# A change to a kernel

A Trainium2 kernel in raw Bass. Each change is traced through the code before it is run; then its result is given, and at the end why.

## The inputs

From the reference program:

~~~python
D_MODEL = 1024
BATCH = 1
SEQ = 512
DEPTH = 1
HEAD_DIM = 64
SCALE = HEAD_DIM ** -0.5
EPS = 1e-6
NEG = -1e30
DIL_PAIRS = ((128, 1), (512, 4), (2048, 16))
N_DIL_GROUPS = len(DIL_PAIRS)
HEADS_A = 8
WIDTH_A = N_DIL_GROUPS * HEADS_A * HEAD_DIM
OUT_A = HEADS_A * HEAD_DIM
ROT_DIM_A = HEAD_DIM // 4
THETA_PARTIAL = 500000.0
HEADS_B_Q = 8
HEADS_B_KV = 2
WIDTH_B_Q = HEADS_B_Q * HEAD_DIM
WIDTH_B_KV = HEADS_B_KV * HEAD_DIM
OUT_B = WIDTH_B_Q
Q_BLOCK = 128
GRID_W = 64
THETA_AXIAL = 10000.0
N_BRANCHES = 2
IN_COLS = 3 * WIDTH_A + WIDTH_B_Q + 2 * WIDTH_B_KV + N_BRANCHES * D_MODEL
N_EXPERTS = 32
TOP_K = 4
D_FF = 1024
SWIGLU_LIMIT = 7.0
SWIGLU_ALPHA = 1.702
EXPERT_BLOCK = 128
DEPTH_2 = 2
CHUNK = 64
NEG_INF = -1e30
N_BRANCH = 3
BR_WIDTH = 512
SGU_BLOCK = 128
SGU_GROUPS = 8
SGU_GROUP_DIM = BR_WIDTH // SGU_GROUPS
MLA_HEADS = 8
MLA_NOPE = 64
MLA_ROPE = 32
MLA_V = 64
MLA_QK = MLA_NOPE + MLA_ROPE
MLA_Q_RANK = 256
MLA_KV_RANK = 128
ROPE_BASE = 10000.0
def setup_inputs(seed=0):
    out = dict(first_inputs(seed))
    for name, value in second_inputs(seed + 1).items():
        if name != "x":
            out[name + "_2"] = value
    return out
def setup_inputs(seed=0):
    import zlib
    import numpy as np
    out = dict(_drawn_inputs(seed))
    spreads = {}
    factors = {'b_gate': 6.055,
     'kn_a': 4.745,
     'qn_b': 3.036,
     'b_gate_up': 3.193,
     'b_down': 3.562,
     'sgu_ln_b_2': 5.314,
     'mla_q_norm_g_2': 5.081,
     'mla_kv_norm_g_2': 3.425}
    for name, (base, spread) in spreads.items():
        noise = np.random.default_rng([zlib.crc32(name.encode()), seed]).standard_normal(out[name].shape)
        drawn = base * np.exp(spread * noise) if base else spread * noise
        out[name] = __import__('jax').numpy.asarray(drawn.astype(out[name].dtype))
    for name, factor in factors.items():
        out[name] = (out[name] * factor).astype(out[name].dtype)
    return out
~~~

## The kernel

This version passes the check below. Parts that the changes do not touch are left out, as marked.

~~~python
from contextlib import ExitStack
import numpy as np
import concourse.bass as bass
from concourse import mybir
P = 128
S = 512
TT = S // P
D = 1024
E = 64
EPS = 1e-6
NEG = -1e30
ATT_SCALE = E ** -0.5
DILATIONS = ((128, 1), (512, 4), (2048, 16))
GRID_W = 64
NE, TOPK = 32, 4
# ... lines 16 to 57 left out
    parts = [
        ("ident", np.eye(P)), ("ropeA_c", tiled(ca)), ("ropeA_s", tiled(sa)),
        ("ropeB_c", tiled(np.concatenate([rc, cc], 1))), ("ropeB_s", tiled(np.concatenate([rs, cs], 1))),
        ("ropeM_c", tiled(cm)), ("ropeM_s", tiled(sm)),
        ("chunk_mask", np.concatenate([np.zeros((P, S - P)), chunk], 1)), ("zeros", np.zeros((P, S))),
        ("before", (r[:, None] < r[None, :]) * 1.0), ("ones", np.ones((P, P))),
# ... lines 64 to 69 left out
class At(dict):
    def of(self, name):
        return self.get(name, 0)
    def step(self, by, times=1):
        for k, v in by.items():
            self[k] = self.of(k) + times * v
    def inside(self, i, by):
        c = At(self)
        for k, v in by.items():
            c[k] = self.of(k) + i * v
        return c
def build(nc, A, out):
    ctx = ExitStack()
    with ctx:
        consts = constant_parts()
        AR = ctx.enter_context(nc.sbuf_tensor("arena", [P, 53200], F32))
        PS = ctx.enter_context(nc.psum_tensor("banks", [P, 8, 512], F32))
        H2D = nc.dram_tensor("h2_rows", [S, D], F32, kind="Internal").ap()
        YD = nc.dram_tensor("expert_rows", [S * TOPK, D], F32, kind="Internal").ap()
        X, HT, W, CON = 0, 4096, 8192, 12288
        off = CON
        CO = {}
# ... lines 92 to 95 left out
        GAINS = off
        off += 512
        MASKA = off
        MW = TT * WIDE
        off += MW // 2
        SC = off
# ... lines 102 to 104 left out
        GROW = SM + 1024
        BIG = GROW + 1536
        LB = BIG + 6144
        POST = MASKA
        def v(o, n, p=P, p0=0):
            return AR[p0:p0 + p, o:o + n]
        def v2(o, a, b, p=P, p0=0):
            return AR[p0:p0 + p, o:o + a * b].rearrange("p (a b) -> p a b", a=a)
# ... lines 113 to 118 left out
        hT = v2(HT, 8, S)
        Wh = [v2(W, 4, 512), v2(W + 2048, 4, 512)]
# ... lines 121 to 133 left out
        SEM = {n: ctx.enter_context(nc.semaphore(n)) for n in names}
# ... lines 135 to 138 left out
        def up(count):
            return count + BASE
# ... lines 141 to 143 left out
        V, AC, G, PE = nc.vector, nc.scalar, nc.gpsimd, nc.tensor
# ... lines 145 to 156 left out
        class Stage:
            def __init__(self, counts, sp=None, pe=None, act=None, dve=None, pool=None, lead=None, fenced=True):
                self.counts = counts
                self.fenced = fenced
                self.lead = lead
                self.of_sp, self.of_pe, self.of_act, self.of_dve, self.of_pool = sp, pe, act, dve, pool
            def done(self, c):
                c.step(self.counts)
            def sp(self, sp, c):
                if self.fenced:
                    c["fence"] = c.of("fence") + 1
                if self.of_sp:
                    self.of_sp(sp, c)
                self.done(c)
            def pe(self, pe, c):
                if self.fenced:
                    fence("pe", pe, c)
                if self.of_pe:
                    self.of_pe(pe, c)
                self.done(c)
            def act(self, act, c):
                if self.fenced:
                    fence("act", act, c)
                if self.of_act:
                    self.of_act(act, c)
                self.done(c)
            def dve(self, dve, c):
                if self.fenced:
                    fence("dve", dve, c)
                if self.of_dve:
                    self.of_dve(dve, c)
                self.done(c)
            def pool(self, pool, c):
                if self.fenced:
                    fence("pool", pool, c)
                if self.of_pool:
                    self.of_pool(pool, c)
                self.done(c)
        def tr_pe(pe, c, k, ins):
            n = c.of("tr") + k
            pe.wait_ge(SEM["tr_free"], up(n - 3))
            apart(pe, n - 3)
            for q, a in enumerate(ins):
                m = 1
                for s_ in a.shape[1:]:
                    m *= s_
                last = PE.transpose(PS[0:m, 4 + k % 4, q * P:q * P + a.shape[0]], a, ident)
            last.then_inc(SEM["tr"], 1)
        def tr_out(eng, who, c, k, dst, cnt, m=P):
            eng.wait_ge(SEM["tr"], up(c.of("tr") + k + 1))
# ... lines 207 to 214 left out
        def dense_sp(sp, c, k, src, plain=0, quartered=0, done=None):
            D_, F = c.of("D") + plain, c.of("F") + quartered
            M = c.of("M") + (plain if done is None else done)
            for h in range(2):
                dst, s_ = src(h)
                if h == 0:
                    sp.wait_ge(SEM["w0_free"], up(D_))
                    sp.wait_ge(SEM["mixed_w"], up(4 * F - 1))
                    sp.wait_ge(SEM["part_mm"], up(7 * F - 6))
                else:
                    sp.wait_ge(SEM["mm"], up(4 * M))
                    sp.wait_ge(SEM["mixed_w"], up(4 * F))
                    sp.wait_ge(SEM["part_mm"], up(7 * F - 2))
                sp.dma_start(dst, s_).then_inc(SEM["w0_in" if h == 0 else "w1_in"], 16)
        def dense_pe(pe, c, k, lhsT, kt, ncols, before=None, moving=None, early=None):
            T, L = c.of("T") + k, c.of("L") + k
            for h in range(2):
                pe.wait_ge(SEM["w0_in" if h == 0 else "w1_in"], 16 * L + 16)
                for tt in range(TT):
                    if h == 0:
                        pe.wait_ge(SEM["ev"], up(4 * T + tt - 3))
                        if tt == 0:
                            pe.wait_ge(SEM["part_out"], up(4 * c.of("F")))
# ... lines 238 to 241 left out
                    if kt == 1:
                        hc = ncols // 2
                        last = PE.matmul(PS[:, tt, h * hc:(h + 1) * hc], lhsT(0, tt), Wh[h][:, 0, 0:hc],
                                         start=True, stop=True)
                    else:
                        for q in range(kt // 2):
                            kk = h * (kt // 2) + q
                            if moving:
                                last = PE.matmul(PS[:, tt], Wh[h][:, q, tt * P:(tt + 1) * P], moving(kk),
                                                 start=(kk == 0), stop=(kk == kt - 1))
                            else:
                                last = PE.matmul(PS[:, tt, 0:ncols], lhsT(kk, tt), Wh[h][:, q, 0:ncols],
                                                 start=(kk == 0), stop=(kk == kt - 1))
                    if h == 1:
                        last.then_inc(SEM["mm"], 1)
# ... lines 257 to 274 stand in the diff
                for name, x, y, op in (("S1", "A21", "A22", ALU.add), ("S2", "S1", "A11", ALU.subtract),
                                       ("S4", "A12", "S2", ALU.subtract), ("S3", "A11", "A21", ALU.subtract)):
                    V.tensor_tensor(self.a(name), self.a(x), self.a(y), op).then_inc(SEM["mixed_h"], 1)
                    V.drain()
            def mix(self, dve, c, f, n=512, some=(0, 1, 2, 3)):
                L, F, w = c.of("L") + f, c.of("F") + f, n // 2
# ... lines 281 to 288 stand in the diff
                T, L, F, w = c.of("T") + k, c.of("L") + f, c.of("F") + f, n // 2
                width = 256 if across else w
                def product(i, x, y, bank, first, last_of=True):
# ... lines 292 to 311 stand in the diff
                pe.wait_ge(SEM["mixed_h"], up(4 * self.made + 1))
                pe.wait_ge(SEM["ev"], up(4 * T - 1))
                product(2, "S1", "T1", 2, True, False)
                pe.wait_ge(SEM["mixed_w"], up(4 * F + 2))
                pe.wait_ge(SEM["mixed_h"], up(4 * self.made + 2))
                pe.wait_ge(SEM["part_out"], up(4 * F + 1))
                product(3, "S2", "T2", 0, False, False)
                pe.wait_ge(SEM["mixed_h"], up(4 * self.made + 3))
                pe.wait_ge(SEM["part_out"], up(4 * F + 2))
                product(4, "S4", "B22", 2, False)
                pe.wait_ge(SEM["mixed_w"], up(4 * F + 3))
                pe.wait_ge(SEM["mixed_h"], up(4 * self.made + 4))
                pe.wait_ge(SEM["part_out"], up(4 * F + 3))
                product(5, "S3", "T3", 0, False)
                pe.wait_ge(SEM["mixed_w"], up(4 * F + 4))
                pe.wait_ge(SEM["ev"], up(4 * T))
                product(6, "A22", "T4", 3, True)
            def act(self, act, c, k, f, i, n=512, across=False):
                T, F, w = c.of("T") + k, c.of("F") + f, 256 if across else n // 2
                bank, after, read = ((0, 1, 3), (2, 3, 1), (0, 4, 2), (0, 6, 0))[i]
                act.wait_ge(SEM["part_mm"], up(7 * F + after))
                act.wait_ge(SEM["ev"], up(4 * T - read))
                AC.activation(v(self.parts[i], 2 * w), PS[:, bank, 0:2 * w], ACT.Copy).then_inc(SEM["part_out"], 1)
            def dve(self, dve, c, k, f, i, dst, n=512, across=False):
                F, w = c.of("F") + f, 256 if across else n // 2
                row, col = ((0, 0), (0, 1), (1, 1), (1, 0))[i]
                if across:
                    row, col = col, row
                to = dst[:, 2 * row:2 * row + 2, w * col:w * col + w]
                def of(bank):
                    return PS[:, bank, 0:2 * w].rearrange("p (t x) -> p t x", t=2)
                bank, after, put = ((1, 2, 1), (2, 5, 3), (None, 6, 4), (3, 7, 4))[i]
                dve.wait_ge(SEM["part_mm"], up(7 * F + after))
# ... lines 345 to 350 stand in the diff
            return 4 * (c.of("M") + k) + tt + 1
        def rows(ap2d, kt, h, c0, ncols):
            src = ap2d.rearrange("(k p) n -> p k n", p=P)[:, h * (kt // 2):(h + 1) * (kt // 2), bass.ds(c0, ncols)]
            return Wh[h][:, 0:kt // 2, 0:ncols], src
        NORM = {"norm_sq": 4, "norm_ms": 4, "norm_sd": 4, "norm_h": 4, "grow": 1, "tr": 8}
        class Norm:
            def __init__(self, gain, hb_at, wait_x):
                self.gain, self.wait_x = gain, wait_x
                self.hb_at = hb_at
                self.ss, self.sd = v(SM + 56, 4), v(SM + 60, 4)
            def hb(self, c):
                return v2(self.hb_at(c), TT, D)
            def back(self, c):
                return c.inside(-1, NORM)
            def lead(self, sp, c):
                sp.dma_start(v(GROW, D), self.gain(c).partition_broadcast(P)).then_inc(SEM["grow_in"], 16)
# ... lines 367 to 375 left out
            def mean(self, dve, c, tt):
                dve.wait_ge(SEM["norm_sq"], up(c.of("norm_sq") + tt + 1))
                m = self.ss[:, tt:tt + 1]
                V.tensor_scalar(m, m, 1.0 / D, EPS, ALU.mult, ALU.add).then_inc(SEM["norm_ms"], 1)
            def scale(self, dve, c, tt):
# ... lines 381 to 386 left out
                V.scalar_tensor_tensor(self.hb(c)[:, tt], x3[:, tt], sd, v(GROW, D), ALU.mult, ALU.mult).then_inc(SEM["norm_h"], 1)
# ... lines 388 to 391 left out
            def turn_ahead(self, pe, c):
                def begin():
                    self.turn(pe, c, 0)
                    self.turn(pe, c, 1)
                    pe.wait_ge(SEM["tr_free"], up(c.of("tr") + 2))
                return {"begin": begin, (0, 1): lambda: pe.wait_ge(SEM["tr_free"], up(c.of("tr") + 4)),
                        (1, 0): lambda: self.turn(pe, c, 2), (1, 1): lambda: self.turn(pe, c, 3)}
        def first_norm():
            def act_(act, c):
# ... lines 401 to 407 left out
            def dve_(dve, c):
# ... lines 409 to 413 left out
            def pe_(pe, c):
# ... lines 415 to 418 left out
        def rotate(dst, src, tc, ts, nh, nb, half, paired=False):
# ... lines 420 to 431 left out
            if paired:
                def by(a):
                    return a.rearrange("p (s a) e -> p s a e", s=2)
                to = dst.rearrange("p (a s) e -> p s a e", s=2)
                return V.tensor_tensor(to, by(cu), by(cv3), ALU.add)
            return V.tensor_tensor(dst, cu, cv3, ALU.add)
        def qk_tile(k, cfg, prev, next_n=512):
# ... lines 439 to 444 left out
            def pe_(pe, c):
# ... lines 446 to 450 left out
                if late:
                    hooks = {(5, 0): turn(0), (6, 0): turn(1)}
                elif prev:
                    hooks = {(2, 0): turn(0), (2, 1): turn(1), (5, 0): turn(2), (6, 0): turn(3)}
                else:
                    hooks = norm_mix.turn_ahead(pe, norm_mix.back(c))
                Q1.pe(pe, c, k, k, n, hooks=hooks)
            def act_(act, c):
# ... lines 459 to 495 left out
            def dve_(dve, c):
# ... lines 497 to 546 left out
        QKC = {"tr": 4, "T": 1, "F": 1, "L": 1, "qk_sq": 4, "qk_ms": 4, "qk_sd": 4, "qk_ready": 4, "tile": 1}
        PARTS2 = [GAINS, MASKA + 1024, GROW + 1024, CO["ropeB_c"]]
# ... lines 549 to 615 left out
        def attention(a):
# ... lines 617 to 643 left out
            def pe_(pe, c):
# ... lines 645 to 663 left out
                def filling(steps):
                    for n in steps:
                        t, kk = n // 8, n % 8
# ... lines 667 to 670 left out
                        last = PE.matmul(PS[:, 7], fill["still"](fill["tiles"][t], kk), fill["moving"](fill["tiles"][t], kk),
                                         start=(kk == 0), stop=(kk == 7))
# ... lines 673 to 697 left out
            def act_(act, c):
# ... lines 699 to 719 left out
            def dve_(dve, c):
# ... lines 721 to 799 left out
        def transpose_stage(items):
# ... lines 801 to 811 left out
            def pe_(pe, c):
                for k, tt, q, src, dst in units():
                    tr_pe(pe, c, k, [src[:, tt, (4 * q + a) * P:(4 * q + a + 1) * P] for a in range(4)])
            def dve_(dve, c):
                for k, tt, q, src, dst in units():
                    if k % 2 == 1:
                        dve.wait_ge(SEM["tr_free"], up(c.of("tr") + k))
                        apart(dve, c.of("tr") + k)
                        tr_out(dve, "dve", c, k, place(dst, q, tt), 4)
            def act2(act, c):
                for k, tt, q, src, dst in units():
                    if k % 2 == 0:
                        act.wait_ge(SEM["tr_free"], up(c.of("tr") + k))
# ... lines 825 to 840 stand in the diff
                dense_sp(sp, c0, 0, gate_weights(c0, 0, over))
            def branch_weights(sp, c0, n, b):
                src = w_branch(c0, b).rearrange("(k p) n -> p k n", p=P)
                for h in range(2):
                    sp.dma_start(wb(n, b, h), src[:, 2 * h:2 * h + 2, n * 512:n * 512 + 512]).then_inc(SEM[f"wb{h}_in"], 16)
            def sp_(sp, c0):
# ... lines 847 to 868 stand in the diff
                        if h == 0:
                            pe.wait_ge(SEM["ev"], up(4 * T + tt - 3))
# ... lines 871 to 877 stand in the diff
            def pe_(pe, c0):
# ... lines 879 to 900 stand in the diff
                            continue
# ... lines 902 to 919 stand in the diff
                if nbr == 2:
                    Q(c0).mix(dve, c0, 0, some=(0, 1))
                    Q(c0).sums_dve(dve)
                    Q(c0).mix(dve, c0, 0, some=(2, 3))
                else:
# ... lines 925 to 963 stand in the diff
        def out_products(mT, turn_last, w_out):
            def lead(sp, c0):
                dense_sp(sp, c0, 0, lambda h: rows(w_out(c0), 8, h, 0, 512))
            def sp_(sp, c0):
                dense_sp(sp, c0, 1, lambda h: rows(w_out(c0), 8, h, 512, 512), plain=1)
            def pe_(pe, c0):
                def copied(tt):
                    pe.wait_ge(SEM["tr_free"], up(c0.of("tr")))
                for n in range(0, 2):
                    if n == 0:
                        pe.wait_ge(SEM["tr_free"], up(c0.of("tr") - 4))
                    dense_pe(pe, c0.inside(n, {"T": 1, "L": 1}), 0, lambda kk, tt: mT[:, kk, tt * P:(tt + 1) * P], 8, 512,
                             None if n else copied, early=None if n else lambda tt: turn_last(pe, c0, tt))
            return lead, sp_, pe_
        def out_stage(mT, turn_last, w_out):
            lead, sp0, pe0 = out_products(mT, turn_last, w_out)
            def sp_(sp, c):
                sp0(sp, c)
                sp.wait_ge(SEM["mm"], up(made(c, 1, TT - 1)))
# ... lines 983 to 987 left out
            def dve_(dve, c0):
                dve.wait_ge(SEM["x_nat"], 16)
                for n in range(0, 2):
                    for tt in range(TT):
                        dve.wait_ge(SEM["mm"], up(made(c0, n, tt)))
                        xs = v(X + tt * D + n * 512, 512)
                        V.tensor_tensor(xs, xs, PS[:, tt], ALU.add).then_inc(SEM["ev"], 1)
# ... lines 995 to 997 left out
            def act_(act, c):
# ... lines 999 to 1004 left out
            def pe_(pe, c):
                pe0(pe, c)
                def logits(tt):
                    pe.wait_ge(SEM["tr_free"], up(c.of("tr") + 2 * tt + 2))
                    for k in range(8):
                        last = PE.matmul(PS[:, tt, 0:NE], hT[:, k, tt * P:(tt + 1) * P],
                                         v2(WR, 8, NE)[:, k], start=(k == 0), stop=(k == 7))
                    last.then_inc(SEM["logit_mm"], 1)
# ... lines 1013 to 1015 left out
                pe.wait_ge(SEM["ev"], up(unit(c, 1, 0)))
# ... lines 1017 to 1024 left out
        GATES, GT, BT = R + 2560, R + 2624, R + 3200
        WR = R + 3712
        TAB = QST
        FOUND = TAB + 224 + NE * LPE
        KINDS, KEYS, PLACES = FOUND + 9, TAB + 512, TAB + 768
        XG, XT, AT_, Y_, GS_, US_, SG_ = HT, HT + 1024, HT + 2048, W, W + 1024, W + 1536, W + 2048
        LISTS = LPE * NE
        BD = MASKA
        ALLR, ALLT, TOK = W + 2640, W + 2640 + LPE * NE, W + 2600
        BE, BCOL, FEW, NBLK = SM + 64, SM + 128, SM + 192, SM + 256
        def weights_in(sp, u, of):
            to, src = (v(BIG + 4096 * u, 4096), of(A["w_up"], u)) if u < 4 else (v(BIG + 2048 * (u + 4), 2048), of(A["w_down"], u - 4))
# ... lines 1037 to 1047 left out
        def router_stage():
# ... lines 1049 to 1051 left out
            NOM = R + 1952
            M = v2(NOM + NE, TT, NE)
# ... lines 1054 to 1063 left out
            gates = v2(GATES, TT, 4)
            def lead(sp, c):
# ... lines 1066 to 1069 left out
            def pe_(pe, c):
# ... lines 1071 to 1073 left out
                for q in range(3):
                    last = PE.matmul(PS[:, 1, 64 + NE * q:160], v(CO["ones"], P), v(NOM + NE, 96 - NE * q), start=False, stop=True,
                                     skip_group_check=True)
# ... lines 1077 to 1104 left out
            def act_(act, c):
# ... lines 1106 to 1109 left out
            def dve_(dve, c):
# ... lines 1111 to 1269 left out
        def part(q, k):
            return 4 * (q // 2) + 2 * (k // 4) + q % 2
# ... lines 1272 to 1275 left out
        def expert_stage():
# ... lines 1277 to 1390 left out
            def act_(act, c):
# ... lines 1392 to 1430 left out
            def dve_(dve, c):
# ... lines 1432 to 1438 left out
                with dve.Fori(0, nb) as j:
                    e = entry(dve, BE, j, NE - 1)
                    here = entry(dve, BCOL, j, LISTS - 1)
                    after = entry(dve, BCOL, j + 2, LISTS - 1)
# ... lines 1443 to 1469 left out
            def pool_(pool, c):
# ... lines 1471 to 1478 left out
                def scatter(n):
# ... lines 1480 to 1483 left out
                    G.indirect_dma_start(out=YD, out_offset=bass.IndirectOffsetOnAxis(ap=rsc.bitcast(U32), axis=0),
                                         in_=y, in_offset=None,
                                         bounds_check=S * TOPK - 1, oob_is_err=False).then_inc(SEM["scattered"], 16)
# ... lines 1487 to 1502 left out
        def combine_stage():
            def sp_(sp, c):
# ... lines 1505 to 1508 left out
            def dve_(dve, c):
# ... lines 1510 to 1522 left out
            def act_(act, c):
# ... lines 1524 to 1527 left out
                        norm_pre.copy(act, c, tt - 1)
                norm_pre.copy(act, c, TT - 1)
            return Stage(NORM, sp=sp_, dve=dve_, act=act_)
        def output_stage():
            def sp_(sp, c):
                for tt in range(TT):
                    sp.wait_ge(SEM["x_done"], up(8 + tt + 1))
                    sp.dma_start(out[0, tt * P:(tt + 1) * P], x3[:, tt]).then_inc(SEM["x_out"], 16)
                sp.wait_ge(SEM["x_out"], 64)
            return Stage({}, sp=sp_)
        YA, YB, YC = BIG, BIG + 2048, BIG + 4096
        def wl(name):
# ... lines 1540 to 1546 stand in the diff
            def sp_(sp, c, some=None):
                for k in some or range(1, len(cols)):
                    dense_sp(sp, c, k0 + k, lambda h: rows(w2(c), 8, h, *cols[k]), quartered=k)
            def pe_(pe, c):
                for k, (c0, n) in enumerate(cols):
                    q2(c).pe(pe, c, k, k, n, k in across, norm_pre.turn_ahead(pe, norm_pre.back(c)) if normed and k == 0 else {})
            def act_(act, c, k, *parts):
                for i in parts:
                    q2(c).act(act, c, k, k, i, cols[k][1], k in across)
            def dve_(dve, c, k, dst, *parts):
                for i in parts:
                    q2(c).dve(dve, c, k, k, i, dst, cols[k][1], k in across)
                    if i == 3 and k + 1 < len(cols):
                        q2(c).mix(dve, c, k + 1, cols[k + 1][1])
            return lead, sp_, pe_, act_, dve_
        def sgu_stage():
            U, Vv, Z, WS, SCR, ROW = (LB + o for o in (0, 2048, 4096, 6144, 7168, 9216))
            lead, sp0, pe0, act0, dve0 = fast_hT(0, [(0, 512), (512, 512), (1024, 512)], normed=True)
            st = v(SM, 16)
            def sp_(sp, c):
                sp.wait_ge(SEM["norm_h"], up(c.of("norm_h")))
                l = c.of("layer")
                sp.dma_start(v(POST, D), A["post_g_2"][bass.ds(l, 1)].rearrange("o w -> (o w)").partition_broadcast(P)).then_inc(
# ... lines 1570 to 1572 left out
                sp.dma_start(v2(WS, 8, P), A["sgu_w_T"][bass.ds(l, 1)].rearrange("o s g t -> s (o g) t")).then_inc(SEM["ws_in"], 16)
                sp.dma_start(v(ROW, 1024), A["sgu_ln"][bass.ds(l, 1)].rearrange("o w -> (o w)").partition_broadcast(P)).then_inc(SEM["ws_in"], 16)
                sp.dma_start(v(SM + 32, 8), A["sgu_b_T"][bass.ds(l, 1)].rearrange("o t g -> t (o g)")).then_inc(SEM["ws_in"], 16)
                sp0(sp, c)
            def pe_(pe, c):
# ... lines 1578 to 1584 left out
            def act_(act, c):
# ... lines 1586 to 1588 left out
                for tt in range(TT):
                    act.wait_ge(SEM["ev"], up(unit(c, 1, 1 if tt < 2 else 3)))
# ... lines 1591 to 1600 left out
                for tt in range(TT):
                    if tt == 2:
                        act0(act, c, 2, 3)
                    act.wait_ge(SEM["ev"], up(unit(c, 2, 1 if tt < 2 else 3)))
                    last = AC.activation(v(YA + 512 * tt, 512), v(Z + 512 * tt, 512), ACT.Sigmoid)
                last.then_inc(SEM["z_sig"], 1)
            def dve_(dve, c):
# ... lines 1608 to 1656 left out
        def latent_stages():
            lead, sp0, pe0, act0, dve0 = fast_hT(0, [(1536, 416), (1952, 512)], across=(1,))
# ... lines 1659 to 1662 left out
            def sp_(sp, c):
# ... lines 1664 to 1669 left out
            def act_(act, c):
# ... lines 1671 to 1692 left out
            def dve_(dve, c):
# ... lines 1694 to 1720 left out
            def pe_(pe, c):
# ... lines 1722 to 1785 left out
            turned = Stage({"tr": 16}, pe=pe3, act=copy3("act", 0), dve=copy3("dve", 1))
# ... lines 1787 to 1810 left out
        def early_gate(tt):
            return LB + (6656, 7680, 6144, 7168)[tt]
        def chunk_stages():
            c0s = 1952 + 512
            lead, sp0, pe_, act0, dve0 = fast_hT(0, [(c0s, 512), (c0s + 512, 512), (c0s + 1024, 512)], across=(0, 1))
            def sp_(sp, c):
# ... lines 1817 to 1825 left out
            def act_(act, c):
# ... lines 1827 to 1832 left out
            def dve_(dve, c):
# ... lines 1834 to 1877 left out
            gate_fill = {"tiles": (0, 1, 2, 3), "units": ((0, 3), (4, 7), (8, 11), (12, 15)), "counts": {"fw": 2},
                         "ready": lambda pe, c: pe.wait_ge(SEM["fill_w"], 16 * c.of("fw") + 32),
                         "still": lambda t, kk: hT[:, kk, t * P:(t + 1) * P], "moving": lambda t, kk: v(GATE_W + 512 * kk, 512),
                         "out_sem": "sig_in", "out_count": lambda c: c.of("sig"), "ready_out": lambda dve, c: None,
# ... lines 1882 to 1887 left out
        def out_post_stage(mT, turn_last, w_out, YO):
            lead, products_sp, pe_ = out_products(mT, turn_last, w_out)
# ... lines 1890 to 1892 left out
            def sp_(sp, c):
                products_sp(sp, c)
            def act_(act, c):
                more = c.of("layer") == 0
                for n in range(2):
                    for tt in range(TT):
                        act.wait_ge(SEM["mm"], up(made(c, n, tt)))
# ... lines 1900 to 1911 left out
            def dve_(dve, c):
                more = c.of("layer") == 0
                dve.wait_ge(SEM["post_in"], 16 * c.of("layer") + 16)
                for n in range(2):
                    for tt in range(TT):
                        s_ = st[:, tt:tt + 1]
                        dve.wait_ge(SEM["post_sq"], up(c.of("post_sq") + 4 * n + tt + 1))
                        if n:
                            V.tensor_tensor(s_, sq[:, tt:tt + 1], sq[:, 4 + tt:5 + tt], ALU.add)
                            V.drain()
                            V.tensor_scalar(s_, s_, 1.0 / D, EPS, ALU.mult, ALU.add).then_inc(SEM["post_ms"], 1)
                        V.tensor_tensor(yo[:, tt, n * 512:(n + 1) * 512], PS[:, tt], v(POST + 512 * n, 512), ALU.mult).then_inc(SEM["ev"], 1)
# ... lines 1924 to 1930 left out
                                norm_pre.scale(dve, c, tt)
            return Stage({"T": 2, "L": 2, "M": 2, "D": 2, "post_sq": 8, "post_ms": 4, "post_sd": 4, **NORM}, sp=sp_, pe=pe_, act=act_, dve=dve_, lead=lead, fenced=False)
        load = constants()
        norm_mix = Norm(lambda c: A["norm_mix_g"], lambda c: BIG, lambda act, c, tt: act.wait_ge(SEM[f"x{tt}_in"], 16))
        norm_ffn = Norm(lambda c: A["norm_ffn_g"], lambda c: BIG, lambda act, c, tt: act.wait_ge(SEM["ev"], up(unit(c, 1, tt))))
        norm_pre = Norm(lambda c: A["pre_g_2"][bass.ds(c.of("grow") - 2, 1)].rearrange("o w -> (o w)"),
                        lambda c: BIG,
                        lambda act, c, tt: act.wait_ge(SEM["x_done"], up(4 * (c.of("grow") - 2) + tt + 1)))
        mixed = first_norm()
        heads_1 = project_first()
        dilated, grouped = attention_first()
# ... lines 1942 to 1948 stand in the diff
        combine = combine_stage()
        gating = sgu_stage()
        latents, raised, turn_latent, latent_attention = latent_stages()
        heads_2, chunk_attention = chunk_stages()
        YT = [v2(LB, 4, S), v2(YB, 4, S), v2(YC, 4, S)]
# ... lines 1954 to 1960 stand in the diff
        for st in (gating, latents, raised, turn_latent, latent_attention, heads_2,
                   chunk_attention, turn_2, merge_2, out_2):
            for k, n in st.counts.items():
                per_layer[k] = per_layer.get(k, 0) + n
            per_layer["fence"] = per_layer.get("fence", 0) + st.fenced
        block = ctx.enter_context(nc.Block())
        @block.sync
        def _(sp):
            c = At()
            load.sp(sp, c)
            mixed.sp(sp, c)
            heads_1.sp(sp, c)
            merge_1.lead(sp, c)
# ... lines 1974 to 2142 left out
    A = {k: nc.dram_tensor(f"in_{k}", a.shape, mybir.dt.from_np(a.dtype), kind="ExternalInput").ap() for k, a in m.items()}
# ... lines 2144 to 2147 left out
~~~

## The check

Each version is built for the chip and then run in the instruction-level simulator with its race detector on. The run must end, and the outputs must be finite and agree with the reference within bounds. A version can fail by a data race, a semaphore race, a deadlock, NaN or inf, wrong values, a read of memory that it has not written, or a refusal by the build. The simulator fills memory that was never written with NaN and refuses most reads of bytes that still belong to an earlier tile.

## Change 1, to the kernel above

~~~diff
--- before.py
+++ after.py
@@ -257,18 +257,22 @@
                 if h == 0:
                     last.then_inc(SEM["w0_free"], 1)
         class Quarters:
-            def __init__(self, sums, diffs, parts, made):
-                self.sums, self.diffs, self.parts, self.made = sums, diffs, parts, made
+            def __init__(self, sums, diffs, parts, made, still=None, weights=None, arrived=("w0_in", "w1_in"), behind=1):
+                self.sums, self.parts, self.made = sums, parts, made
+                self.diffs = diffs if isinstance(diffs, list) else [diffs + 1024 * i for i in range(4)]
+                self.still, self.weights, self.arrived, self.behind = hT if still is None else still, weights or Wh, arrived, behind
+                self.depth = self.weights[0].shape[1]
             def a(self, name):
+                d = self.depth
                 if name[0] == "S":
-                    return v2(self.sums[int(name[1]) - 1], 4, 256)
+                    return v2(self.sums[int(name[1]) - 1], d, 256)
                 th, kh = int(name[1]) - 1, int(name[2]) - 1
-                return hT[:, 4 * kh:4 * kh + 4, 256 * th:256 * th + 256]
+                return self.still[:, d * kh:d * kh + d, 256 * th:256 * th + 256]
             def b(self, name, w):
                 if name[0] == "T":
-                    return v2(self.diffs + 1024 * (int(name[1]) - 1), 4, w)
+                    return v2(self.diffs[int(name[1]) - 1], self.depth, w)
                 h, right = int(name[1]) - 1, int(name[2]) - 1
-                return Wh[h][:, :, w * right:w * right + w]
+                return self.weights[h][:, :, w * right:w * right + w]
             def part(self, i, w):
                 return v2(self.parts[i], 2, w)
             def sums_dve(self, dve):
@@ -281,8 +285,8 @@
                 for i in some:
                     name, x, y, last_use = (("T1", "B12", "B11", 3), ("T2", "B22", "T1", 4),
                                             ("T3", "B22", "B12", 6), ("T4", "B21", "T2", 7))[i]
-                    dve.wait_ge(SEM["w0_in" if i == 0 else "w1_in"], 16 * L + 16)
-                    dve.wait_ge(SEM["part_mm"], up(7 * (F - 1) + last_use))
+                    dve.wait_ge(SEM[self.arrived[0 if i == 0 else 1]], 16 * L + 16)
+                    dve.wait_ge(SEM["part_mm"], up(7 * (F - self.behind) + last_use))
                     V.tensor_tensor(self.b(name, w), self.b(x, w), self.b(y, w), ALU.subtract).then_inc(SEM["mixed_w"], 1)
                     V.drain()
             def pe(self, pe, c, k, f, n=512, across=False, hooks={}):
@@ -292,20 +296,20 @@
                     for t in range(2):
                         if (i, t) in hooks:
                             hooks[i, t]()
-                        for kk in range(4):
+                        for kk in range(self.depth):
                             one, other = self.a(x)[:, kk], self.b(y, w)[:, kk]
                             if across:
                                 one, other = other, one
                             last = PE.matmul(PS[:, bank, t * width:(t + 1) * width], one[:, t * P:(t + 1) * P], other,
-                                             start=(first and t == 0 and kk == 0), stop=(t == 1 and kk == 3), skip_group_check=not first)
+                                             start=(first and t == 0 and kk == 0), stop=(t == 1 and kk == self.depth - 1), skip_group_check=not first)
                     last.then_inc(SEM["part_mm"], 1)
                 if "begin" in hooks:
                     hooks["begin"]()
-                pe.wait_ge(SEM["w0_in"], 16 * L + 16)
+                pe.wait_ge(SEM[self.arrived[0]], 16 * L + 16)
                 pe.wait_ge(SEM["part_out"], up(4 * F))
                 pe.wait_ge(SEM["ev"], up(4 * T - 3))
                 product(0, "A11", "B11", 0, True, False)
-                pe.wait_ge(SEM["w1_in"], 16 * L + 16)
+                pe.wait_ge(SEM[self.arrived[1]], 16 * L + 16)
                 pe.wait_ge(SEM["ev"], up(4 * T - 2))
                 product(1, "A12", "B21", 1, True)
                 pe.wait_ge(SEM["mixed_w"], up(4 * F + 1))
@@ -345,6 +349,23 @@
                 dve.wait_ge(SEM["part_out"], up(4 * F + put))
                 one = self.part(1, w) if bank is None else of(bank)
                 V.tensor_tensor(to, one, self.part((0, 2, 3, 3)[i], w), ALU.add).then_inc(SEM["ev"], 1)
+            def gated(self, dve, c, i, gates, merged, begun):
+                F = c.of("F")
+                row, col = ((0, 0), (0, 1), (1, 1), (1, 0))[i]
+                bank, after, put = ((1, 2, 1), (2, 5, 3), (None, 6, 4), (3, 7, 4))[i]
+                other, to = ((None, 0), (None, 2), (3, 1), (None, 3))[i]
+                g, m = (a[:, 2 * row:2 * row + 2, 256 * col:256 * col + 256] for a in (gates, merged))
+                dve.wait_ge(SEM["part_mm"], up(7 * F + after))
+                dve.wait_ge(SEM["part_out"], up(4 * F + put))
+                one = self.part(other, 256) if bank is None else PS[:, bank].rearrange("p (t x) -> p t x", t=2)
+                V.tensor_tensor(self.part(to, 256), one, self.part(to, 256), ALU.add)
+                V.drain()
+                V.tensor_tensor(g if begun else m, g, self.part(to, 256), ALU.mult).then_inc(SEM["ev"], 1)
+                if begun:
+                    V.drain()
+                    V.tensor_tensor(m, m, g, ALU.add)
+                if i % 2:
+                    V.drain().then_inc(SEM["applied"], 2)
         def unit(c, k, tt):
             return 4 * (c.of("T") + k) + tt + 1
         def made(c, k, tt):
@@ -825,16 +846,23 @@
                         apart(act, c.of("tr") + k)
                         tr_out(act, "act", c, k, place(dst, q, tt), 4)
             return Stage({"tr": total}, pe=pe_, act=act2, dve=dve_)
-        def merge_stage(base, WB, GS, nbr, yT, w_branch, w_gate, gate_bias, gb_at, Q, early=None):
+        def merge_stage(base, WB, GS, nbr, yT, w_branch, w_gate, gate_bias, gb_at, Q, QB_, early=None):
             merged = v2(base, TT, D)
             over = 1 if early else 0
-            KC = {"T": 2 * nbr - over, "M": nbr, "F": nbr - over, "L": nbr - over, "B": nbr, "sig": 4 * nbr}
+            all_gates = 2 * nbr - over
+            def at(c0, n, b, branch):
+                g = n * nbr + b - over
+                c = At(c0)
+                c["T"] = c0.of("T") + over + 2 * g + branch
+                c["F"] = c0.of("F") + 2 * g + branch
+                c["L"] = c0.of("B") + n * nbr + b if branch else c0.of("L") + g
+                c["sig"] = c0.of("sig") + 4 * (n * nbr + b)
+                return c
             def wb(n, b, h):
                 return v2((GS if over and not n + b else WB) + 1024 * h, 2, 512)
-            def of_gates(n, b):
-                return b if n else b - over
-            def gate_at(n, b, tt):
-                return GS + 512 * tt if n or b >= over else early(tt)
+            WBs = [v2(WB + 1024 * h, 2, 512) for h in range(2)]
+            def branch_of(c0, n, b):
+                return QB_(c0, n * nbr + b - over, yT[b], WBs)
             def gate_weights(c0, n, b):
                 return lambda h: rows(w_gate[0](c0), 8, h, n * 512 + w_gate[1] + b * D, 512)
             def lead(sp, c0):
@@ -847,22 +875,22 @@
                 sp_after(sp, c0)
                 sp.dma_start(v(gb_at, nbr * D), gate_bias(c0).partition_broadcast(P)).then_inc(SEM["gb_in"], 16)
                 for n in range(0, 2):
-                    c = c0.inside(n, KC)
                     for b in range(nbr):
-                        if n or b > over:
-                            dense_sp(sp, c, b, gate_weights(c0, n, b), quartered=of_gates(n, b), done=-n * nbr)
-                        if n or b >= over:
-                            sp.wait_ge(SEM["mm"], up(4 * (c.of("M") + b)))
+                        g = n * nbr + b - over
+                        if g > 0:
+                            dense_sp(sp, c0, g, gate_weights(c0, n, b), quartered=2 * g - 1, done=0)
+                            sp.wait_ge(SEM["part_mm"], up(7 * (c0.of("F") + 2 * g)))
+                        if g >= 0:
                             branch_weights(sp, c0, n, b)
-            merged_3, turned = merged, v2(base + 4096, 8, S)
+            turned = v2(base + 4096, 8, S)
             def place(n, tt):
                 d4 = turned[:, 4 * n:4 * n + 4]
                 return d4[:, :, tt * P:(tt + 1) * P]
             def turn(pe, c0, n, tt):
-                pe.wait_ge(SEM["applied"], up(c0.inside(n, KC).of("sig") + 4 * (nbr - 1) + tt + 1))
-                tr_pe(pe, c0, 4 * n + tt, [merged_3[:, tt, (4 * n + a) * P:(4 * n + a + 1) * P] for a in range(4)])
-            def branch(pe, c, n, b):
-                T, F, B = c.of("T") + b + of_gates(n, b) + 1, c.of("F") + of_gates(n, b) + 1, c.of("B") + b
+                pe.wait_ge(SEM["applied"], up(c0.of("sig") + 4 * (n * nbr + nbr - 1) + tt + 1))
+                tr_pe(pe, c0, 4 * n + tt, [merged[:, tt, (4 * n + a) * P:(4 * n + a + 1) * P] for a in range(4)])
+            def whole_branch(pe, c0):
+                T, F, B = c0.of("T"), c0.of("F"), c0.of("B")
                 for h in range(2):
                     pe.wait_ge(SEM[f"wb{h}_in"], 16 * B + 16)
                     for tt in range(TT):
@@ -871,7 +899,7 @@
                             if tt == 0:
                                 pe.wait_ge(SEM["part_out"], up(4 * F))
                         for q in range(2):
-                            last = PE.matmul(PS[:, tt], yT[b][:, 2 * h + q, tt * P:(tt + 1) * P], wb(n, b, h)[:, q],
+                            last = PE.matmul(PS[:, tt], yT[0][:, 2 * h + q, tt * P:(tt + 1) * P], wb(0, 0, h)[:, q],
                                              start=(h + q == 0), stop=(h + q == 2))
                         if h == 1:
                             last.then_inc(SEM["mm"], 1)
@@ -879,22 +907,21 @@
                 def ahead(tt):
                     return lambda: turn(pe, c0, 0, tt)
                 for n in range(0, 2):
-                    c = c0.inside(n, KC)
                     for b in range(nbr):
                         hooks = {(2, 0): ahead(0), (2, 1): ahead(1), (4, 0): ahead(2), (4, 1): ahead(3)} if n and not b else {}
                         if n or b >= over:
-                            Q(c).pe(pe, c, b + of_gates(n, b), of_gates(n, b), hooks=hooks)
-                        branch(pe, c, n, b)
+                            Q(c0).pe(pe, at(c0, n, b, 0), 0, 0, hooks=hooks)
+                            branch_of(c0, n, b).pe(pe, at(c0, n, b, 1), 0, 0)
+                        else:
+                            whole_branch(pe, c0)
             def act_(act, c0):
                 for n in range(0, 2):
-                    c = c0.inside(n, KC)
                     for b in range(nbr):
+                        c, cb = at(c0, n, b, 0), at(c0, n, b, 1)
                         def sig(tt):
-                            act.wait_ge(SEM["sig_in"], up(c.of("sig") + 4 * b + tt + 1))
-                            g = v(gate_at(n, b, tt), 512)
+                            act.wait_ge(SEM["sig_in"], up(c.of("sig") + tt + 1))
+                            g = v(GS + 512 * tt if n or b >= over else early(tt), 512)
                             AC.activation(g, g, ACT.Sigmoid).then_inc(SEM["sig_out"], 1)
-                        def part(i):
-                            Q(c).act(act, c, b + of_gates(n, b), of_gates(n, b), i)
                         if not n and b < over:
                             for tt in range(TT):
                                 sig(tt)
@@ -902,18 +929,23 @@
                         def back(tt):
                             if n and not b:
                                 tr_out(act, "act", c0, tt, place(0, tt), 4)
-                        part(0)
-                        part(1)
+                        gates, branch = Q(c0), branch_of(c0, n, b)
+                        gates.act(act, c, 0, 0, 0)
+                        gates.act(act, c, 0, 0, 1)
                         back(0)
                         back(1)
-                        part(2)
+                        gates.act(act, c, 0, 0, 2)
                         back(2)
                         back(3)
                         sig(0)
                         sig(1)
-                        part(3)
+                        gates.act(act, c, 0, 0, 3)
+                        branch.act(act, cb, 0, 0, 0)
                         sig(2)
                         sig(3)
+                        branch.act(act, cb, 0, 0, 1)
+                        branch.act(act, cb, 0, 0, 2)
+                        branch.act(act, cb, 0, 0, 3)
                 for tt in range(TT):
                     tr_out(act, "act", c0, 4 + tt, place(1, tt), 4)
             def dve_(dve, c0):
@@ -925,39 +957,37 @@
                     Q(c0).mix(dve, c0, 0)
                 dve.wait_ge(SEM["gb_in"], 16 * c0.of("gb") + 16)
                 for n in range(0, 2):
-                    c = c0.inside(n, KC)
                     for b in range(nbr):
-                        def result(i):
-                            Q(c).dve(dve, c, b + of_gates(n, b), of_gates(n, b), i, v2(GS, TT, 512))
+                        c, cb = at(c0, n, b, 0), at(c0, n, b, 1)
+                        gates, branch = Q(c0), branch_of(c0, n, b)
+                        if not n and b < over:
+                            for tt in range(TT):
+                                dve.wait_ge(SEM["sig_out"], up(c.of("sig") + tt + 1))
+                                dve.wait_ge(SEM["mm"], up(made(c0, 0, tt)))
+                                V.tensor_tensor(merged[:, tt, 0:512], v(early(tt), 512), PS[:, tt], ALU.mult).then_inc(SEM["ev"], 1)
+                                V.drain().then_inc(SEM["applied"], 1)
+                            continue
                         def logits(tt):
                             g = v(GS + 512 * tt, 512)
                             V.tensor_tensor(g, g, v(gb_at + b * D + n * 512, 512), ALU.add).then_inc(SEM["sig_in"], 1)
-                        def apply(tt):
-                            dve.wait_ge(SEM["sig_out"], up(c.of("sig") + 4 * b + tt + 1))
-                            dve.wait_ge(SEM["mm"], up(made(c, b, tt)))
-                            g = v(gate_at(n, b, tt), 512)
-                            m = v(base + tt * D + n * 512, 512)
-                            V.tensor_tensor(g if b else m, g, PS[:, tt], ALU.mult).then_inc(SEM["ev"], 1)
-                            if b:
-                                V.drain()
-                                V.tensor_tensor(m, m, g, ALU.add)
-                            V.drain().then_inc(SEM["applied"], 1)
-                        if n or b >= over:
-                            result(0)
-                            result(1)
+                        branch.mix(dve, cb, 0, some=(0, 1))
+                        dve.wait_ge(SEM["part_mm"], up(7 * (cb.of("F") - 2) + 6))
+                        branch.sums_dve(dve)
+                        branch.mix(dve, cb, 0, some=(2, 3))
+                        for i in (0, 2):
+                            gates.dve(dve, c, 0, 0, i, v2(GS, TT, 512))
+                            gates.dve(dve, c, 0, 0, i + 1, v2(GS, TT, 512))
                             V.drain()
-                            logits(0)
-                            logits(1)
-                            result(2)
-                            result(3)
-                            V.drain()
-                            logits(2)
-                            logits(3)
-                            if n * nbr + b + 1 < 2 * nbr:
-                                Q(c).mix(dve, c, of_gates(n, b) + 1)
-                        for tt in range(TT):
-                            apply(tt)
-            merge = Stage({"T": 4 * nbr - over, "M": 2 * nbr, "F": 2 * nbr - over, "L": 2 * nbr - over, "B": 2 * nbr, "sig": 8 * nbr, "gb": 1, "tr": 8}, sp=sp_, pe=pe_, act=act_, dve=dve_, lead=lead)
+                            logits(i)
+                            logits(i + 1)
+                        if n * nbr + b + 1 < 2 * nbr:
+                            gates.mix(dve, at(c0, *divmod(n * nbr + b + 1, nbr), 0), 0)
+                        for i in range(4):
+                            if i % 2 == 0:
+                                dve.wait_ge(SEM["sig_out"], up(c.of("sig") + i + 2))
+                            branch.gated(dve, cb, i, v2(GS, TT, 512), merged[:, :, 512 * n:512 * n + 512], b > 0)
+            merge = Stage({"T": 4 * nbr - over, "M": over, "F": 2 * all_gates, "L": all_gates, "B": 2 * nbr, "sig": 8 * nbr, "gb": 1, "tr": 8},
+                          sp=sp_, pe=pe_, act=act_, dve=dve_, lead=lead)
             def turn_last(pe, c, tt):
                 turn(pe, c.inside(1, {"sig": -8 * nbr, "tr": -8}), 1, tt)
             return merge, turn_last, turned, branch_weights
@@ -1540,7 +1570,9 @@
             return lambda c: A[name][bass.ds(c.of("layer"), 1)].rearrange("o a b -> (o a) b")
         w2 = wl("w_in_2")
         def q2(c):
-            return Quarters([LB + 17258 + 1024 * i for i in range(4)], LB + 13162, PARTS2, 2 + c.of("layer"))
+            return Quarters([LB + 17258 + 1024 * i for i in range(4)], LB + 13162, PARTS2, 6 + 6 * c.of("layer"))
+        def q2_far(c):
+            return Quarters([LB + 17258 + 1024 * i for i in range(4)], LB + 13162, PARTS2, 6 + 6 * c.of("layer"), behind=2)
         def fast_hT(k0, cols, across=(), normed=False):
             def lead(sp, c):
                 dense_sp(sp, c, k0, lambda h: rows(w2(c), 8, h, *cols[0]))
@@ -1942,7 +1974,9 @@
         merge_1, turn_last_1, mT, _ = merge_stage(
             BIG + 4096, BIG + 12288, BIG + 14336, 2, [v2(OA, 4, S), v2(OB, 4, S)], lambda c, b: A["w_proj_a"] if b == 0 else A["w_proj_b"],
             (lambda c: w_in, 5376), lambda c: A["b_gate"], BIG + 16384,
-            lambda c: Quarters([BIG + 18432, BIG + 19456, BIG + 20480, BIG + 25600], BIG, PARTS2, 1))
+            lambda c: Quarters([BIG + 18432, BIG + 19456, BIG + 20480, BIG + 25600], BIG, PARTS2, 1, behind=2),
+            lambda c, g, yT, w: Quarters([SC, SC + 512, SC + 1024, SC + 5120], [SC + 2048, SC + 2560, SC + 4096, SC + 4608], PARTS2, 2 + g,
+                                         yT, w, ("wb0_in", "wb1_in"), 2))
         out_1 = out_stage(mT, turn_last_1, lambda c: A["w_out"])
         route = router_stage()
         experts = expert_stage()
@@ -1954,7 +1988,9 @@
         turn_2 = transpose_stage([(v2(YA, TT, 512), YT[0], 4)])
         merge_2, turn_last_2, mT2, branch_weights_2 = merge_stage(
             LB + 4096, PTS, LB + 2048, 3, YT, lambda c, b: A["w_branch_2"][bass.ds(c.of("layer"), 1)].rearrange("o n c d -> (o n) c d")[b],
-            (w2, 4512), lambda c: A["gate_b_2"][bass.ds(c.of("layer"), 1)].rearrange("o w -> (o w)"), SC, q2, early_gate)
+            (w2, 4512), lambda c: A["gate_b_2"][bass.ds(c.of("layer"), 1)].rearrange("o w -> (o w)"), SC, q2_far,
+            lambda c, g, yT, w: Quarters([YA + 512 * i for i in range(4)], [LB + 10240 + 512 * i for i in range(4)], PARTS2,
+                                         7 + 6 * c.of("layer") + g, yT, w, ("wb0_in", "wb1_in"), 2), early_gate)
         out_2 = out_post_stage(mT2, turn_last_2, wl("w_out_2"), LB)
         output = output_stage()
         per_layer = {"layer": 1}
~~~

### Trace

1. The diff, hunk by hunk.
 - `Quarters.__init__`, `a`, `b`: new `still`, `weights`, `arrived`, `behind`, `depth`; `diffs` becomes a list.
 - `mix`: semaphores come from `self.arrived`, distance from `self.behind`.
 - `pe`: loops over `self.depth`, waits on `self.arrived`.
 - `gated`: new; reads PSUM banks 1, 2, 3, rewrites the parts, multiplies by gates in GS, adds into `merged`, increments `ev` and `applied` (by 2).
 - `merge_stage`: `at()` replaces `KC`; branches run as seven-product quarters; `mm` waits become `part_mm`; `whole_branch` keeps the early branch; the stage counts change.
 - Instances: `made` becomes 6 + 6·layer; `q2_far`; branch sums and diffs in SC (merge_1) and in YA and LB+10240 (merge_2).

2. Shapes. `WBs` halves are [128, 2, 512], so `depth` is 2. `self.still[:, d * kh:d * kh + d, ...]` covers tiles 0–1 and 2–3 of the 4 in `yT[b]`. Each S and T holds 2·256 = 512 words, matching the 512-word spacing. Each product fills one bank with two 256-column halves, and `stop=(t == 1 and kk == self.depth - 1)` follows the depth. For gates `depth` is `Wh[0].shape[1]` = 4, and the list form gives `diffs + 1024 * i` as before.

3. Do the totals agree with `at()`? For nbr=2, over=0, g runs 0..3: T offsets 0..7, total `4 * nbr - over` = 8; F total 8; L total 4. For nbr=3, over=1, g runs 0..4: T is 1 + 2g + branch, so 1..10, with 0 taken by `whole_branch`; total 11. F total is 10, L is 5, M is `over` = 1, matching four `mm` increments. Branch L is B + n·nbr + b, counting the early `wb` load as 0. All agree.

4. `mixed_h` rounds. merge_1 gates use 1, its branches 2..5, so layer 0 starts at 6. Each layer has one `q2` round and five branches at 7..11, and the next layer starts at 12 = 6 + 6. The first round, 0, belongs to code left out but was followed by 1 before. This closes on `6 + 6 * c.of("layer")`.

5. Does `gated` compute the same quarters? The former pairs are bank 1 + part 0, bank 2 + part 2, part 1 + part 3, bank 3 + part 3. The table `((None, 0), (None, 2), (3, 1), (None, 3))` gives exactly these, and part 3 is rewritten only at i=3, after i=2 read it. The slices of GS and `merged` are both [128, 2, 256]. Only one tensor input is in PSUM, which the Trainium skill's PSUM page requires of VectorE.

6. Can ACT overwrite a part while `gated` still uses it? ACT waits for `ev` at 4T−3, 4T−1, 4T−2, 4T for parts 0, 1, 2, 3. Those are the first, third, second and fourth `ev` of the earlier unit. In `gated` part 0 is last read at i=0, part 2 at i=1, part 1 at i=2, part 3 at i=3, and `ev` sits on the multiply that reads it. The preceding `V.drain()` finishes the PSUM read. Safe.

7. Same-engine hazards. Add, drain, multiply, drain, accumulate are separated. The i=0 accumulate and the i=1 work touch different columns. Each odd i ends with a drain. The next gate's write of GS comes after the i=3 drain.

8. Is `applied` right after jumps of two? i=0 and 1 finish rows 0–1 in both column halves, then +2; i=2 and 3 finish rows 2–3. `turn` waits for tt+1 over a base of four per branch. tt=0 passes at 2 with row 0 complete, tt=2 at 4. The semaphore rule pages name an increment of 1 for compute engines; they print no refusal of 2 on a drain. A small residual risk remains.

9. Gate weights in flight. For g=1 in merge_1, `quartered=2 * g - 1` gives F = F0+1: `mixed_w` 4F0+3 and `part_mm` 7F0+1 for half 0, then 4F0+4 and 7F0+5 for half 1. That is unit F0, the previous gate. Middle g=2: F0+3, through unit F0+2. Correct.
 Branch weights wait for `7 * (c0.of("F") + 2 * g)`, so branch g−1 has all seven products done; product 6 itself waited for all four mixes, so DVE reads are covered too. At g=0 of merge_2 the old `mm` wait is gone, but the early branch sits at GS and the new load goes to PTS. `sp_after(sp, c0)` precedes it; its body is left out.

10. Sums and diffs reuse. Branch `mix` has `behind` 2, so it waits on branch g−1, the last reader of those T buffers. `sums_dve` is preceded by `7 * (cb.of("F") - 2) + 6`; the last S reader, S3, is the sixth product, so 6 suffices. `q2_far` at g=0 looks two units back, although the last head unit is one back. That unit's DVE result i=3 already waited for its seventh product on the same queue, so order holds.

11. Is there a waiting cycle? DVE waits for `wb0_in` and `wb1_in` of g before evacuating gate g. SP needs only branch g−1's products, and those need its ACT copies and the previous gate's `ev`s. ACT copies 1..3 follow `sig(2)`, `sig(3)`, whose logits DVE issues before waiting for the next gate's weights. `branch.act` 0 precedes `sig(2)` and needs branch product 0, which needs `part_out` 4F (after `gates.act` 3) and the gate's first `ev`. No edge returns.
 `gates.mix` of the next unit precedes `gated`; its weights need only five products of gate g. The next gate's hooks (2,0)..(4,1) wait for `applied`, which DVE supplies before `branch.mix` of that unit. Closed.

12. Sigmoid. ACT does sig 0 and 1 after two logits; `gated` waits for `sig_out` 2 at i=0 and 4 at i=2. The early branch still waits tile by tile. No unset gate is read.

13. Bank reuse into `dense_pe`. Bank 0 waits for `part_out` 4F; banks 1, 2, 3 wait for `ev` 4T−2, 4T−1, 4T, after reads at i=0, i=1, i=3. Ordered.

14. Placement. merge_2 diffs at LB+10240..12288 lie in the upper half of `turned` (LB+8192..12288). `place(1, tt)` is written only after `applied` of the last branch; tt=0 and 1 are turned at i=1, which waited for `part_mm` 5 only. Could ACT then write that half while T3 or T4 is read? The turns for n=1 come from `turn_last` on PE, behind product 6 in PE's program order. The tensor page states that matmuls complete in order, so T reads are finished. Half 0 ends at LB+10240.
 YA holds the sums after `turn_2` consumed it, behind the stage's fence. `gb_at` SC uses 3072 words, away from these. In merge_1, SC offsets 0..1536, 2048..3072 and 4096..5632 are taken; the definitions past SC, and PTS, are left out.

15. Weighing. Counts, parts, banks and weights all close on printed waits. The riskiest new access is the in-place rewrite of the part buffers in `gated`, closed by `ev` on the multiply together with `act.wait_ge(SEM["ev"], up(4 * T - read))`. What remains is unseen: a live tenant in the SC scratch or PTS, which would be a race, or an objection to the increment of 2. The forecast is a pass.

Verdict before the run: it passes the check (chance of passing: 75 in 100).

### Result

The version failed with a semaphore race.

~~~text
SemaphoreRace: SP (I-465) increments semaphore 121:wb0_in from 80 to 96 and is not ordered after PE (I-5215)'s wait for it >= 80, which can be met by SP (I-458) (incremented it to 80) and also by this update: on hardware the wait may pass after either.
~~~

## Trying a fix

The waiting PE instruction is `pe.wait_ge(SEM[f"wb{h}_in"], 16 * B + 16)` in `whole_branch`. merge_1 makes four branch loads, so B is 4 in layer 0 and the wait is for 80, met by SP's early load. SP's next `branch_weights`, at g=0 of merge_2, raises `wb0_in` to 96. The change replaced its wait for `mm` with `part_mm`, which stands only under `g > 0`. Step 9 saw the wait go but weighed only the addresses, GS against PTS. The second load can therefore fill the count before PE's wait has passed. The repair must order that load after both of the early branch's waits. Its fourth `mm` increment does so for `wb0_in` and `wb1_in` alike. From g=1, seven products of branch g-1 already order the loads.

~~~diff
--- before.py
+++ after.py
@@ -882,4 +882,5 @@
                             sp.wait_ge(SEM["part_mm"], up(7 * (c0.of("F") + 2 * g)))
                         if g >= 0:
+                            sp.wait_ge(SEM["mm"], up(4 * (c0.of("M") + over)))
                             branch_weights(sp, c0, n, b)
             turned = v2(base + 4096, 8, S)
~~~

With `over` 1 the wait needs all four `mm` increments of `whole_branch`, which follow both `wb` waits in PE's order. With `over` 0 it asks only for earlier stages' count. No cycle appears: the early branch needs its own load and earlier evacuations, not the load that SP now holds back. Stage counts and space are unchanged. What may still show is another fault hidden by this one, such as a tenant of SC or PTS in left-out code. Chance of passing: 77 in 100.

The patched version passed the check.

The patched version passed, which bears out the missing order; it was not run on a chip. The patch cures the fault: all four of the early branch's `mm` increments now precede the g=0 load. It gives up only the overlap of that load with the early branch. The section above says that the repair must order the load after both waits; that is too strict, because ordering it after the early load's own increments of `wb0_in` and `wb1_in` would also be safe. From g=1, and where `over` is 0, the wait asks for a count of `mm` already due, so it adds no needed order there. No other printed place shows the slip.

## Why change 1 failed

An increment that a wait does not count, but that could meet it in place of a counted one, is safe only when it is ordered after the wait or after the increments counted; two DMA loads give neither by themselves. The Trainium skill's DMA page adds that on a chip the later load's engine increments can fill the count while earlier data is still stale. Before the change, the `mm` wait at n=0, b=1 protected these lines.

The trace in hindsight. Step 9 reached the place and closed it wrongly: it asked only whether the new load overwrites bytes still in use. It did not ask what else the removed wait ordered.

`branch_weights` increments the same two semaphores whatever the destination, and `whole_branch` waits on both at `16 * B + 16`. Step 3 had even counted the early load as branch 0, so setting its count beside the next load's would have shown two loads possibly in flight on one semaphore. Step 15's statement that counts "all close on printed waits" is therefore false as well.

The doubt in step 8 about adding 2 to `applied` was no fault for the check: the patched version keeps it.

To carry over. When a wait before a DMA is removed, check the completion semaphore as well as the destination: a load into a different buffer that increments the same semaphore must be ordered after the consumer's wait for the previous load, or after the increments which that wait counts.
